# A change to a kernel

A Trainium2 kernel in raw Bass. Each change is traced through the code before it is run; then its result is given, and at the end why.

## The inputs

From the reference program:

~~~python
D_MODEL = 1024
BATCH = 1
SEQ = 256
DEPTH = 1
DEC_BATCH = 8
DEC_SEQ = 4
PAST_LEN = 2048
PAGE_SIZE = 128
N_META = 16
D_HG = D_MODEL // 2
HG_HEADS = 4
HG_DK = D_HG // HG_HEADS
HG_DV = D_HG // HG_HEADS
HG_CHUNK = 16
D_SSM = D_MODEL - D_HG
SSM_GROUP = 16
SSM_GROUPS = D_SSM // SSM_GROUP
SSM_STATE = 64
D_IN = 4 * D_HG + D_SSM
PEER_HEADS = 8
PEER_NKEYS = 128
PEER_EXPERTS = PEER_NKEYS * PEER_NKEYS
PEER_TOPK = 16
PEER_DHALF = 128
PEER_BLOCK = 256
DN_ALPHA = (2.0 * DEPTH) ** 0.25
DN_BETA = (8.0 * DEPTH) ** -0.25
LN_EPS = 1e-5
RMS_EPS = 1e-6
kernel_name = 'hymba_hgrn2_s5_peer_step'
F32 = jnp.float32
~~~

The reference program's inputs, by name, type and shape:

~~~text
x_prompt: float32 [1, 256, 1024]
x_sample: float32 [8, 4, 1024]
state_hgrn: float32 [1, 8, 4, 128, 128]
state_ssm_re: float32 [1, 8, 32, 64]
state_ssm_im: float32 [1, 8, 32, 64]
meta_tokens: float32 [16, 1024]
ln_emb_g: float32 [1024]
ln_emb_b: float32 [1024]
lb_logits: float32 [2, 512]
w_in: float32 [1, 1024, 2560]
b_in: float32 [1, 2560]
hg_norm_g: float32 [1, 512]
ssm_a_re: float32 [1, 32, 64]
ssm_a_im: float32 [1, 32, 64]
ssm_log_dt: float32 [1, 32]
ssm_b_re: float32 [1, 32, 64, 16]
ssm_b_im: float32 [1, 32, 64, 16]
ssm_c_re: float32 [1, 32, 16, 64]
ssm_c_im: float32 [1, 32, 16, 64]
ssm_d: float32 [1, 512]
w_glu: float32 [1, 512, 512]
b_glu: float32 [1, 512]
w_out: float32 [1, 1024, 1024]
ln1_g: float32 [1, 1024]
ln1_b: float32 [1, 1024]
peer_w_q: float32 [1, 1024, 2048]
peer_keys: float32 [1, 8, 2, 128, 128]
peer_u: float32 [1, 16384, 1024]
peer_v: float32 [1, 16384, 1024]
ln2_g: float32 [1, 1024]
ln2_b: float32 [1, 1024]
~~~

## The kernel

This version passes the check below. Parts that the changes do not touch are left out, as marked.

~~~python
from contextlib import ExitStack
import concourse.bass as bass
from concourse import mybir
from concourse.alu_op_type import AluOpType as ALU
ACT = mybir.ActivationFunctionType
F32 = mybir.dt.float32
F32R = mybir.dt.float32r
U8 = mybir.dt.uint8
U32 = mybir.dt.uint32
AX = mybir.AxisListType.X
P = 128
D = 1024
DC = D // P
META, SEQ, NB, NS = 16, 256, 8, 4
NPROMPT = META + SEQ
NSAMP = NB * NS
NT = NPROMPT + NSAMP
TILES = [(0, 128), (128, 128), (256, 48)]
T2P = 16
HEADS = 4
DHG = 512
NPAIR = 16
SC = 4
NCH = NT // SC
NCP = NPROMPT // SC
PH = 8
# ... lines 27 to 32 stand in the diff
LOWEST = -3.4028234663852886e38
# ... lines 34 to 39 left out
for _name, _n in (("bq", 4), ("bf", 4), ("bu", 4), ("bglu", 4), ("lb0", 4), ("lb1", 4), ("are", 16),
                  ("aim", 16), ("ldt", 16), ("d", 16), ("h0", 2 * NPAIR * NB)):
# ... lines 42 to 48 stand in the diff
        ARENA = 16512
        def at(name, first, shape, dt=F32):
            return nc.alloc_sbuf_tensor_at(name, shape, dt, offset=ARENA + 4 * first)
        def sem(name):
            return ctx.enter_context(nc.semaphore(name))
        bank = [ctx.enter_context(nc.psum_tensor(f"bank{i}", [P, 512], F32)) for i in range(8)]
# ... lines 55 to 64 stand in the diff
        pool_tmp = at("pool_tmp", 19872, [P, 4, 256])
        v_tok = at("v_tok", 17824, [P, 3, DHG])
        gate = at("gate", 19360, [P, 3, DHG])
        keysT = at("keysT", 17824, [P, 2 * PH, NK])
        toep = at("toep", 20896, [P, NPAIR, P])
        rows_ln1 = at("rows_ln1", 20896, [P, 2, D])
# ... lines 71 to 90 left out
        x_tok = at("x_tok", 36864, [P, 3, D])
        ident = at("ident", 39936, [P, P])
        iota = at("iota", 40064, [P, P])
# ... lines 94 to 112 left out
        store = at("store", 0, [P, NK, NP])
        xw = at("xw", 40192, [P, 2, DC, NP], F32R)
        raw = at("raw", 44800, [P, 4, D])
        parts = at("parts", 48896, [P, 4, 2, D // 2], F32R)
        idx_f = at("idx_f", 30688, [P, 3, 3, P])
        SPLIT = 80
# ... lines 119 to 125 left out
        tk_ab = at("tk_ab", 32480, [P, 2, 2, TOPK], U32)
# ... lines 127 to 139 stand in the diff
        y_t = at("y_t", 0, [P, DC, NT])
        rows_ln2 = at("rows_ln2", 2432, [P, 2, D])
# ... lines 142 to 150 left out
        stats = vec(36)
        mv = vec(6)
        rstd = vec(6)
        lbv = vec(24)
        rms = vec(12)
        JOBS = [("xT", t, i) for t in range(3) for i in range(2)]
# ... lines 157 to 163 left out
        for h in LEVELS:
            JOBS += [("att", h, t) for t in level_tiles(h)]
            if h == 0:
                JOBS += [("y", b) for b in range(3)]
        JOBS += [("kend", t) for t in range(3)]
# ... lines 169 to 178 stand in the diff
        ps_read = [sem(f"ps_read{i}") for i in range(8)]
# ... lines 180 to 191 stand in the diff
        masks_sem = sem("masks_sem")
# ... lines 193 to 199 left out
        rows1_sem = sem("rows1_sem")
        s0_sem = sem("s0_sem")
        out_sem = sem("out_sem")
        uv_landed = [sem(f"uv_landed{i}") for i in range(4)]
        dch, ach, pch = sem("vector_chain"), sem("scalar_chain"), sem("gpsimd_chain")
        ln_var = sem("ln_var")
        ln_std = sem("ln_std")
        x0_ready = sem("x0_ready")
# ... lines 208 to 239 left out
        glu_s = sem("glu_s")
        x1_ready = sem("x1_ready")
        xw_ready = sem("xw_ready")
# ... lines 243 to 245 left out
        hi_ready = sem("hi_ready")
        lo_ready = sem("lo_ready")
# ... lines 248 to 254 stand in the diff
        wlo_ready = sem("wlo_ready")
        zero_ready = sem("zero_ready")
        yT_ready = sem("yT_ready")
        yj_full = sem("yj_full")
        yj_read = sem("yj_read")
        rows2_sem = sem("rows2_sem")
        y_out_ready = sem("y_out_ready")
# ... lines 262 to 266 left out
            def link(ins):
                count[0] += 1
                ins.then_inc(s, 1)
                eng.wait_ge(s, count[0])
# ... lines 271 to 288 left out
        def mask(h, t):
# ... lines 290 to 292 left out
            else:
# ... lines 294 to 302 stand in the diff
        a_bar = (ar, ai)
# ... lines 304 to 318 stand in the diff
            def load_w(n):
                if n >= 2:
                    computed(sp, *W_LAST[n - 2])
                w, c0 = w_groups[n]
                sp.dma_start(w_ring[:, n % 2, :, :],
                             w[:, c0:c0 + 512].rearrange("(c p) e -> p c e", p=P)).then_inc(w_loaded[n % 2], 16)
# ... lines 325 to 327 left out
            sp.dma_start(rows_v[:, 0:2, :].rearrange("p a b -> p (a b)"),
                         rows_in[2, :].partition_broadcast(P)).then_inc(rowsv_sem, 16)
            sp.dma_start(rows_v[:, 2, :], rows_in[7, 0:DHG].partition_broadcast(P)).then_inc(rowsv_sem, 16)
# ... lines 331 to 350 left out
            for i in range(2):
                sp.dma_start(rows_ln1[:, i, :], rows_in[3 + i, :].partition_broadcast(P)).then_inc(rows1_sem, 16)
# ... lines 353 to 355 left out
            sp.dma_start(keysT[:, :, :], keys_t).then_inc(keys_sem, 16)
            sp.wait_ge(fins_ready, 1)
            sp.dma_start(ssm_out, fins[:, :, :, :].rearrange("p a b c -> p (a b c)")).then_inc(out_sem, 16)
            evacuated(sp, "S", 2)
            sp.dma_start(hg_prompt.rearrange("h k v -> k h v"), s_prompt[:, :, :]).then_inc(out_sem, 16)
# ... lines 361 to 378 stand in the diff
            sp.dma_start(y_prompt[0:112, :], x_tok[META:P, 0, :]).then_inc(out_sem, 16)
            sp.wait_ge(y_out_ready, 2)
            sp.dma_start(y_prompt[112:240, :], x_tok[:, 1, :]).then_inc(out_sem, 16)
            sp.wait_ge(y_out_ready, 3)
            sp.dma_start(y_prompt[240:256, :], x_tok[0:T2P, 2, :]).then_inc(out_sem, 16)
            sp.dma_start(y_sample, x_tok[T2P:48, 2, :]).then_inc(out_sem, 16)
            sp.wait_ge(out_sem, 16 * 14)
        @block.tensor
        def _(pe):
            def begin(*name):
                n = J[name]
                if n >= 8:
                    pe.wait_ge(ps_read[n % 8], n // 8)
                return bank[n % 8]
            mm = nc.tensor.matmul
# ... lines 394 to 398 left out
            def x_transposes(kind, t):
                t0, n = TILES[t]
                for i in range(2):
                    transposes((kind, t, i), [(x_tok[:n, t, (4 * i + c) * P:(4 * i + c + 1) * P], n)
                                              for c in range(4)])
# ... lines 404 to 407 left out
            def weights(n):
                pe.wait_ge(w_loaded[n % 2], 16 * (n // 2 + 1))
                return w_ring[:, n % 2, :, :]
# ... lines 411 to 528 left out
            for g in range(NB):
# ... lines 530 to 533 left out
                last.then_inc(ps_full, 1)
            pe.wait_ge(z_moved, 16 * 16)
            pe.wait_ge(wglu_sem, 16)
            for m in range(4):
                b = begin("glu", m)
                for c in range(4):
                    last = mm(b[:, 0:NT], wglu[:, c, m * P:(m + 1) * P],
                              z_t[:, c, :, :].rearrange("p j n -> p (j n)"), start=c == 0, stop=c == 3)
                last.then_inc(ps_full, 1)
# ... lines 543 to 623 stand in the diff
                for s in range(2):
# ... lines 625 to 631 stand in the diff
                                      skip_group_check=True)
                        if c % 4 == 3:
                            last.then_inc(parts_used, 1)
            pe.wait_ge(yT_ready, 1 + DC)
# ... lines 636 to 643 left out
        @block.scalar
# ... lines 645 to 652 stand in the diff
            A(mag, zr, ACT.Exp).then_inc(mag_ready, 1)
            act.wait_ge(lb_arg, 1)
            A(lbv[:, 0:8], lbv[:, 0:8], ACT.Exp).then_inc(lb_exp, 1)
            act.wait_ge(sin_arg, 1)
            A(sn, r_, ACT.Sin)
            A(cs, absr, ACT.Sin).then_inc(sin_ready, 1)
# ... lines 659 to 664 left out
            for m in range(4):
                computed(act, "u", m)
                b = bank_of("u", m)
                bias = col("bu")[:, m:m + 1]
# ... lines 669 to 722 left out
            A(rms[:, :], rms[:, :], ACT.Sqrt).then_inc(rms_ready, 1)
            for m in range(4):
                computed(act, "glu", m)
                b = bank_of("glu", m)
                readout(A(du[:, 4 * m:4 * m + 4, :].rearrange("p a n -> p (a n)"), b[:, 0:NT], ACT.Sigmoid,
                          bias=col("bglu")[:, m:m + 1]), "glu", m)
            for t, (t0, n) in enumerate(TILES):
# ... lines 730 to 827 stand in the diff
            link(V.tensor_tensor(zi, col("aim"), dt_, ALU.mult))
            link(V.tensor_scalar(kk_, zi, 0.15915494309189535, ROUND, ALU.mult, ALU.add))
            link(V.tensor_scalar(kk_, kk_, ROUND, None, ALU.subtract))
# ... lines 831 to 836 left out
            V.tensor_scalar(absr, t1, -1.0, 1.5707963267948966, ALU.mult, ALU.add).then_inc(sin_arg, 1)
            link(V.tensor_tensor(lbv[:, 20:24], col("lb0"), col("lb1"), ALU.max))
            V.tensor_tensor(lbv[:, 0:4], col("lb0"), lbv[:, 20:24], ALU.subtract)
            V.tensor_tensor(lbv[:, 4:8], col("lb1"), lbv[:, 20:24], ALU.subtract).then_inc(lb_arg, 1)
# ... lines 841 to 932 left out
                readout(V.tensor_tensor(gate[:n, t, :], bank_of("gate", t)[:n, :], rows_v[:n, 1, :], ALU.add),
                        "gate", t)
# ... lines 935 to 1008 left out
            for t, (t0, n) in enumerate(TILES):
# ... lines 1010 to 1012 left out
                V.tensor_tensor(o_tok[:n, t, :], o_tok[:n, t, :], gate[:n, t, :], ALU.mult).then_inc(og_ready, 1)
            for m in range(4):
                evacuated(dve, "glu", m)
                sg = du[:, 4 * m:4 * m + 4, :]
                V.tensor_tensor(ossm_t[:, m, 0:NPROMPT].rearrange("p (n j) -> p j n", j=SC),
# ... lines 1018 to 1033 stand in the diff
                    k = slice(8 * half, 8 * half + 8)
                    for s, v, ix in srcs:
# ... lines 1036 to 1039 left out
                    if half == 0:
                        link(last)
                        for s, v, ix in srcs:
# ... lines 1043 to 1049 stand in the diff
                    V.tensor_copy(tk_idxf[:n, :, :], tk_idx[:n, :, :])
                    link(V.tensor_tensor(tk_cand[:n, :, :, :],
                                         v[:, :, 0, :].unsqueeze(3).broadcast_to([n, 2, TOPK, TOPK]),
# ... lines 1053 to 1075 left out
            V.tensor_tensor(scv, scv, tk_sum[:, :].unsqueeze(2).broadcast_to([P, 24, TOPK]),
                            ALU.subtract).then_inc(tk_neg, 1)
            dve.wait_ge(tk_exp, 1)
            link(V.reduce_sum(tk_sum[:, :], scv, AX))
            link(V.reciprocal(tk_sum[:, :], tk_sum[:, :]))
            for t in range(3):
                V.tensor_tensor(idx_f[:, t, 2, :].rearrange("p (h k) -> p h k", k=TOPK), tk_sc[:, t, :, :],
# ... lines 1083 to 1121 stand in the diff
            for t, (t0, n) in enumerate(TILES):
                for i in range(2):
                    k = 2 * t + i
# ... lines 1125 to 1133 stand in the diff
            G = pool
            G.memset(w1[:, :, :, :, :, :].rearrange("p r a j g c -> p (r a j g c)"), 0.0).then_inc(zeroed, 1)
            G.memset(c_pow[:, :, :, :, :, :].rearrange("p r a t g c -> p (r a t g c)"), 0.0).then_inc(zeroed, 1)
            G.memset(toep[:, :, :].rearrange("p a s -> p (a s)"), 0.0).then_inc(zeroed, 1)
# ... lines 1138 to 1162 left out
            while size < NCP:
                done = 0
                count = min(size, NCP - size)
                while done < count:
                    n = min(14, count - done)
                    src = slice(done, done + n)
                    dst = slice(size + done, size + done + n)
# ... lines 1170 to 1179 left out
            G.memset(att[:, :, :, :].rearrange("p t h s -> p (t h s)"), 0.0).then_inc(zeroed, 1)
# ... lines 1181 to 1188 left out
            tot = pre[:, :, NPROMPT:NT].rearrange("p h (b j) -> p b h j", j=NS)[:, :, :, NS - 1:NS]
            for b in range(NB):
# ... lines 1191 to 1208 stand in the diff
           peer_u, peer_v, ln2_g, ln2_b):
    import numpy as np
    import concourse.bacc as bacc
    from concourse.bass_utils import run_bass_kernel_spmd
    def arr(a):
        return np.asarray(a)
# ... lines 1215 to 1232 left out
    rows = np.stack([arr(ln_emb_g), arr(ln_emb_b), b_in0[1024:2048], arr(ln1_g)[0], arr(ln1_b)[0],
# ... lines 1234 to 1237 left out
    last = [m & ((h < 4) | ((s < T2P) & (t < T2P))) for m, h in zip(full, (0, 1, 2, 4, 8))]
# ... lines 1239 to 1241 left out
    consts = np.concatenate([np.eye(P), np.tile(np.arange(P), (P, 1)), group[:, None] == np.arange(9)[None, :]],
                            axis=1).astype(np.float32)
# ... lines 1244 to 1252 stand in the diff
    outs = {"y_prompt": [SEQ, D], "y_sample": [NSAMP, D], "hg_prompt": [HEADS, P, P],
# ... lines 1254 to 1264 left out
~~~

## The check

Each version is built for the chip and then run in the instruction-level simulator with its race detector on. The run must end, and the outputs must be finite and agree with the reference within bounds. A version can fail by a data race, a semaphore race, a deadlock, NaN or inf, wrong values, a read of memory that it has not written, or a refusal by the build. The simulator fills memory that was never written with NaN and refuses most reads of bytes that still belong to an earlier tile.

## Change 1, to the kernel above

~~~diff
--- before.py
+++ after.py
@@ -27,6 +27,15 @@
 NK = 128
 TOPK = 16
 NP = NT - META
+PTILES = [(0, 128), (128, 128), (256, 32)]
+QB = 2 * PH
+U_ROUND = QB // 4
+V_ROUND = U_ROUND + NK // 4
+ROUNDS = V_ROUND + NK // 4
+V_HALF = 8 * V_ROUND
+BY_ACT = 4
+BY_VEC = 8 - BY_ACT
+BY_POOL = 2
 ALPHA = 2.0 ** 0.25
 LN_EPS = 1e-5
 RMS_EPS = 1e-6
@@ -42,7 +51,7 @@
     COLS[_name] = (sum(n for _, n in COLS.values()), _n)
 NCOLS = sum(n for _, n in COLS.values())
 def trunk(nc, x_prompt, x_sample, meta, state, cols_in, s5bc, rows_in, masks_in, consts_in,
-          w_in, w_glu, w_out, w_q, keys_t, uv,
+          w_in, w_glu, w_out, keys_t, blocks,
           y_prompt, y_sample, hg_prompt, hg_sample, ssm_out):
     ctx = ExitStack()
     with ctx:
@@ -55,10 +64,9 @@
         w_ring = at("w_ring", 0, [P, 2, DC, 512])
         x_t = at("x_t", 8192, [P, DC, NT])
         z_t = at("z_t", 8192, [P, 4, SC, NCH])
-        x1_t = at("x1_t", 8192, [P, DC, NT])
         c_pow = at("c_pow", 10656, [P, 2, NPAIR, 5, 2, 16])
         v_mask = at("v_mask", 10656, [48, 9, DHG])
-        q_peer = at("q_peer", 10656, [P, 2 * PH, NT])
+        q_peer = at("q_peer", 10656, [P, 2 * PH, NP])
         rows_v = at("rows_v", 15776, [P, 3, DHG])
         wglu = at("wglu", 15776, [P, 4, DHG])
         rows_emb = at("rows_emb", 17824, [P, 2, D])
@@ -127,13 +135,12 @@
         tk_abf = at("tk_abf", 32544, [P, 2, 2, TOPK])
         tk_cand = at("tk_cand", 32608, [P, 2, TOPK, TOPK])
         tk_eq = at("tk_eq", 33120, [P, 2, 2, TOPK, TOPK])
-        idx_t = at("idx_t", 40192, [P, 2, NT])
-        g_all = at("g_all", 40800, [P, NT])
-        g_hi = at("g_hi", 41104, [P, NT], F32R)
-        g_lo = at("g_lo", 41408, [P, NT])
-        hot1 = at("hot1", 41712, [P, 8, P], F32R)
-        hot_hi = at("hot_hi", 42736, [P, 8, P], F32R)
-        hot_lo = at("hot_lo", 43760, [P, 8, P], F32R)
+        idx_t = at("idx_t", 40192, [P, 3, NP])
+        hot1 = at("hot1", 41056, [P, 16, P])
+        hot2 = at("hot2", 43104, [P, 2, BY_VEC, P])
+        apart = at("apart", 44128, [P, BY_ACT, P])
+        hot_g = at("hot_g", 44800, [P, 16, P])
+        assert BY_VEC <= 4 and BY_ACT <= 5
         w_hi = at("w_hi", 40192, [P, 2, NP], F32R)
         w_lo = at("w_lo", 40768, [P, 2, NP], F32R)
         zero = at("zero", 41344, [P, 512])
@@ -169,10 +176,16 @@
         JOBS += [("o", 0), ("S", 0), ("o", 1), ("S", 1), ("o", 2), ("S", 2)]
         JOBS += [("Sb", b) for b in range(NB)]
         JOBS += [("glu", m) for m in range(4)] + [("oT", t) for t in range(3)]
-        JOBS += [("mix", t, i) for i in range(2) for t in range(3)]
-        JOBS += [("x1T", t, i) for t in range(3) for i in range(2)]
-        for g in range(4):
-            JOBS += [("Q", 4 * g + m) for m in range(4)] + [("sc", g, t) for t in range(3)]
+        for t in range(3):
+            JOBS += [("mix", t, i) for i in range(2)]
+            if t >= 1:
+                JOBS += [("x1T", t - 1, i) for i in range(2)]
+        JOBS += [("x1T", 2, i) for i in range(2)]
+        for m in range(QB):
+            JOBS += [("Q", m)]
+            if m % 4 == 0 and m > 0:
+                JOBS += [("sc", m // 4 - 1, t) for t in range(3)]
+        JOBS += [("sc", 3, t) for t in range(3)]
         J = {name: n for n, name in enumerate(JOBS)}
         assert len(J) == len(JOBS)
         ps_full = sem("ps_full")
@@ -180,12 +193,20 @@
         def bank_of(*name):
             return bank[J[name] % 8]
         def computed(eng, *name):
-            eng.wait_ge(ps_full, J[name] + 1)
+            if name[0] == "Q":
+                eng.wait_ge(parts_used, 4 + 2 * (name[1] + 1))
+            else:
+                eng.wait_ge(ps_full, sum(other[0] != "Q" for other in JOBS[:J[name] + 1]))
         def readout(ins, *name):
             ins.then_inc(ps_read[J[name] % 8], 1)
         def evacuated(eng, *name):
             eng.wait_ge(ps_read[J[name] % 8], J[name] // 8 + 1)
-        x_in = sem("x_in")
+        def x1_parts(t, i, a):
+            t0, n = TILES[t]
+            m = max(META - t0, 0)
+            return (bank_of("x1T", t, i)[:, 0:4 * n].rearrange("p (c n) -> p c n", n=n)[:, :, m:n],
+                    xw[:, a, 4 * i:4 * i + 4, t0 + m - META:t0 + n - META])
+        x_in = [sem(f"x_in{t}") for t in range(3)]
         cols_sem = sem("cols_sem")
         rows_sem = sem("rows_sem")
         consts_sem = sem("consts_sem")
@@ -248,7 +269,13 @@
         parts_used = sem("parts_used")
         gelu_done = sem("gelu_done")
         idxT_full = sem("idxT_full")
-        hot_ready = sem("hot_ready")
+        idxT_ready = sem("idxT_ready")
+        hot1_vec = sem("hot1_vec")
+        hot1_pool = sem("hot1_pool")
+        hot2_ready = sem("hot2_ready")
+        apart_ready = sem("apart_ready")
+        gate_act = sem("gate_act")
+        gate_pool = sem("gate_pool")
         hot_used = sem("hot_used")
         g_used = sem("g_used")
         whi_ready = sem("whi_ready")
@@ -294,9 +321,8 @@
                 m, w, n = masks[:48, 768 + k * 48:768 + (k + 1) * 48], 48, 48
             return m.unsqueeze(1).broadcast_to([n, HEADS, w])
         w_groups = [(w_in, 2048), (w_in, 512), (w_in, 0), (w_in, 1024), (w_in, 1536),
-                    (w_out, 0), (w_out, 512), (w_q, 0), (w_q, 512), (w_q, 1024), (w_q, 1536)]
-        W_LAST = [("u", 3), ("f", 3), ("q", 3), ("v", 2), ("gate", 2), ("mix", 2, 0), ("mix", 2, 1)]
-        W_LAST += [("Q", 4 * g + 3) for g in range(4)]
+                    (w_out, 0), (w_out, 512)]
+        W_LAST = [("u", 3), ("f", 3), ("q", 3), ("v", 2), ("gate", 2)]
         W_GROUP = {"u": 0, "f": 1, "q": 2, "v": 3, "gate": 4}
         (dt_, zr, zi, mag, sn, cs, ar, ai, kk_, r_, den, nr, t1, t2, cr, ci, p2r, p2i, a4r, a4i,
          m4, absr) = s5v
@@ -304,15 +330,15 @@
         block = ctx.enter_context(nc.Block())
         @block.sync
         def _(sp):
-            sp.dma_start(x_tok[0:META, 0, :], meta).then_inc(x_in, 16)
-            sp.dma_start(x_tok[META:P, 0, :], x_prompt[0:112, :]).then_inc(x_in, 16)
-            sp.dma_start(x_tok[:, 1, :], x_prompt[112:240, :]).then_inc(x_in, 16)
-            sp.dma_start(x_tok[0:T2P, 2, :], x_prompt[240:256, :]).then_inc(x_in, 16)
-            sp.dma_start(x_tok[T2P:48, 2, :], x_sample).then_inc(x_in, 16)
+            sp.dma_start(x_tok[0:META, 0, :], meta).then_inc(x_in[0], 16)
+            sp.dma_start(x_tok[META:P, 0, :], x_prompt[0:112, :]).then_inc(x_in[0], 16)
+            for i in range(2):
+                sp.dma_start(rows_emb[:, i, :], rows_in[i, :].partition_broadcast(P)).then_inc(rows_sem, 16)
+            sp.dma_start(x_tok[:, 1, :], x_prompt[112:240, :]).then_inc(x_in[1], 16)
+            sp.dma_start(x_tok[0:T2P, 2, :], x_prompt[240:256, :]).then_inc(x_in[2], 16)
+            sp.dma_start(x_tok[T2P:48, 2, :], x_sample).then_inc(x_in[2], 16)
             sp.dma_start(cols[:, :], cols_in).then_inc(cols_sem, 16)
             sp.dma_start(s5raw[:, :, :, :].rearrange("p a b c -> p (a b c)"), s5bc).then_inc(cols_sem, 16)
-            for i in range(2):
-                sp.dma_start(rows_emb[:, i, :], rows_in[i, :].partition_broadcast(P)).then_inc(rows_sem, 16)
             sp.dma_start(ident[:, :], consts_in[:, 0:P]).then_inc(consts_sem, 16)
             sp.dma_start(iota[:, :], consts_in[:, P:2 * P]).then_inc(consts_sem, 16)
             sp.dma_start(lane[:, :], consts_in[:, 2 * P:2 * P + 9]).then_inc(consts_sem, 16)
@@ -361,18 +387,21 @@
             for b in range(NB):
                 evacuated(sp, "Sb", b)
                 sp.dma_start(hg_sample[b].rearrange("h k v -> k h v"), s_samp[:, b, :, :]).then_inc(out_sem, 16)
-            for n in range(7, 11):
-                load_w(n)
             computed(sp, "mix", 2, 1)
             sp.wait_ge(out_sem, 16 * 10)
             for s in range(4):
-                sp.dma_start(raw[:, s, :], uv[s]).then_inc(uv_landed[s], 16)
-            with sp.Fori(0, 2 * NK // 4 - 1, 1) as i:
+                sp.dma_start(raw[:, s, :], blocks[s]).then_inc(uv_landed[s], 16)
+            def load_blocks(i):
                 for s in range(4):
                     sp.wait_ge(lo_ready, 8 * i + 2 * (s + 1))
-                    sp.dma_start(raw[:, s, :], uv[bass.ds(4 * i + (s + 4), 1)].squeeze(0)
+                    sp.dma_start(raw[:, s, :], blocks[bass.ds(4 * i + (s + 4), 1)].squeeze(0)
                                  ).then_inc(uv_landed[s], 16)
-            sp.wait_ge(parts_used, 4 * NK + 4)
+            with sp.Fori(0, V_ROUND, 1) as i:
+                load_blocks(i)
+            sp.wait_ge(zero_ready, 1)
+            with sp.Fori(V_ROUND, ROUNDS - 1, 1) as i:
+                load_blocks(i)
+            sp.wait_ge(parts_used, 8 * ROUNDS + 4)
             for i in range(2):
                 sp.dma_start(rows_ln2[:, i, :], rows_in[5 + i, :].partition_broadcast(P)).then_inc(rows2_sem, 16)
             sp.wait_ge(y_out_ready, 1)
@@ -543,81 +572,87 @@
             for t, (t0, n) in enumerate(TILES):
                 pe.wait_ge(og_ready, t + 1)
                 transposes(("oT", t), [(o_tok[:n, t, hd * P:(hd + 1) * P], n) for hd in range(HEADS)])
-            for i in range(2):
-                w = weights(5 + i)
-                for t, (t0, n) in enumerate(TILES):
-                    if i == 0:
-                        evacuated(pe, "oT", t)
-                    if i == 0 and t == 0:
-                        pe.wait_ge(glu_s, 4)
+            for t, (t0, n) in enumerate(TILES):
+                evacuated(pe, "oT", t)
+                if t == 0:
+                    pe.wait_ge(glu_s, 4)
+                for i in range(2):
+                    w = weights(5 + i)
                     b = begin("mix", t, i)
                     for c in range(DC):
                         src = ohg_t[:, c, t0:t0 + n] if c < 4 else ossm_t[:, c - 4, t0:t0 + n]
                         last = mm(b[:n, :], src, w[:, c, :], start=c == 0, stop=c == DC - 1)
                     last.then_inc(ps_full, 1)
-            for t in range(3):
-                pe.wait_ge(x1_ready, t + 1)
-                x_transposes("x1T", t)
+                if t >= 1:
+                    pe.wait_ge(x1_ready, t)
+                    x_transposes("x1T", t - 1)
+            pe.sem_inc(parts_used, 4)
+            pe.wait_ge(x1_ready, 3)
+            x_transposes("x1T", 2)
+            def block_product(b, half, low):
+                for c in range(DC):
+                    if c % 4 == 0:
+                        pe.wait_ge(lo_ready, low(c // 4))
+                    w = parts[:, (half + c // 4) % 4, :, (c % 4) * P:(c % 4 + 1) * P]
+                    for (a, x) in ((0, 0), (0, 1), (1, 0)):
+                        last = mm(b[:, 0:NP], w[:, a, :], xw[:, x, c, :],
+                                  start=(c == 0 and (a, x) == (0, 0)), stop=(c == DC - 1 and a == 1))
+                    if c % 4 == 3:
+                        last.then_inc(parts_used, 1)
             for t in range(3):
                 for i in range(2):
                     evacuated(pe, "x1T", t, i)
-            for g in range(4):
-                w = weights(7 + g)
-                for m in range(4):
-                    b = begin("Q", 4 * g + m)
-                    for c in range(DC):
-                        last = mm(b[:, 0:NT], w[:, c, m * P:(m + 1) * P], x1_t[:, c, :],
-                                  start=c == 0, stop=c == DC - 1)
-                    last.then_inc(ps_full, 1)
+            def key_products(g):
                 if g == 0:
                     pe.wait_ge(keys_sem, 16)
                 for m in range(4):
                     evacuated(pe, "Q", 4 * g + m)
-                for t, (t0, n) in enumerate(TILES):
+                for t, (t0, n) in enumerate(PTILES):
                     b = begin("sc", g, t)
                     for m in range(4):
                         last = mm(b[:n, m * P:(m + 1) * P], q_peer[:, 4 * g + m, t0:t0 + n],
                                   keysT[:, 4 * g + m, :], start=True, stop=True)
                     last.then_inc(ps_full, 1)
+            for m in range(QB):
+                block_product(begin("Q", m), 2 * m, lambda h: 2 * m + h + 1)
+                if m % 4 == 0 and m > 0:
+                    key_products(m // 4 - 1)
+            key_products(3)
             for k in range(8):
                 n = max(j for j in range(len(JOBS)) if j % 8 == k)
                 pe.wait_ge(ps_read[k], n // 8 + 1)
-            pe.wait_ge(xw_ready, 2)
-            pe.sem_inc(parts_used, 4)
             def u_blocks(i):
                 for s in range(4):
                     pe.wait_ge(gelu_done, 4 * i + (s + 1))
-                    for c in range(DC):
-                        if c % 4 == 0:
-                            pe.wait_ge(lo_ready, 8 * i + (2 * s + c // 4 + 1))
-                        w = parts[:, (2 * s + c // 4) % 4, :, (c % 4) * P:(c % 4 + 1) * P]
-                        for (a, x) in ((0, 0), (0, 1), (1, 0)):
-                            last = mm(bank[s][:, 0:NP], w[:, a, :], xw[:, x, c, :],
-                                      start=(c == 0 and (a, x) == (0, 0)), stop=(c == DC - 1 and a == 1))
-                        if c % 4 == 3:
-                            last.then_inc(parts_used, 1)
-            with pe.Fori(0, SPLIT // 4, 1) as i:
+                    block_product(bank[s], 2 * s, lambda h: 8 * i + (2 * s + h + 1))
+            with pe.Fori(U_ROUND, U_ROUND + SPLIT // 4, 1) as i:
                 u_blocks(i)
-            for t, (t0, n) in enumerate(TILES):
+            for t, (t0, n) in enumerate(PTILES):
                 pe.wait_ge(idx_ready, t + 1)
                 for a in range(3):
                     last = nc.tensor.transpose(bank[5 + t][:, a * n:(a + 1) * n], idx_f[:n, t, a, :], ident[:n, :n])
                 last.then_inc(idxT_full, 1)
-            with pe.Fori(SPLIT // 4, NK // 4, 1) as i:
+            with pe.Fori(U_ROUND + SPLIT // 4, V_ROUND, 1) as i:
                 u_blocks(i)
-            pe.wait_ge(gelu_done, NK + 4)
-            pe.sem_inc(hot_used, 8)
-            with pe.Fori(0, NP // 8, 1) as i:
-                for u in range(8):
-                    b = bank[3 + u // 4]
+            pe.wait_ge(gelu_done, 4 * V_ROUND + 4)
+            pe.sem_inc(hot_used, 16)
+            with pe.Fori(0, NP // 16, 1) as i:
+                for u in range(16):
+                    turn, v = u // 8, u % 8
                     if u % 4 == 0:
-                        pe.wait_ge(g_used, 2 * i + (u // 4 + 1))
-                    pe.wait_ge(hot_ready, 24 * i + 3 * (u + 1))
-                    mm(b[:, (u % 4) * P:(u % 4 + 1) * P], hot1[:, u, :], hot_hi[:, u, :], start=True, stop=False)
-                    mm(b[:, (u % 4) * P:(u % 4 + 1) * P], hot1[:, u, :], hot_lo[:, u, :], start=False,
-                       stop=True).then_inc(hot_used, 1)
+                        pe.wait_ge(g_used, 4 * i + (u // 4 + 1))
+                    if v < BY_POOL:
+                        pe.wait_ge(hot1_pool, 2 * BY_POOL * i + (BY_POOL * turn + v + 1))
+                    else:
+                        pe.wait_ge(hot1_vec, 2 * i + (turn + 1))
+                    if v < BY_ACT:
+                        pe.wait_ge(gate_act, 2 * BY_ACT * i + (BY_ACT * turn + v + 2))
+                    else:
+                        pe.wait_ge(gate_pool, 2 * i + (turn + 3))
+                    mm(bank[1 + u // 4][:, (u % 4) * P:(u % 4 + 1) * P], hot1[:, u, :], hot_g[:, u, :],
+                       start=True, stop=True).then_inc(hot_used, 1)
             pe.wait_ge(zero_ready, 1)
-            pe.wait_ge(g_used, 2 + NP // 4)
+            pe.wait_ge(g_used, 4 + NP // 4)
             for k in range(8):
                 mm(bank[k][:, 0:NP], zero[0:1, 0:P], zero[0:1, 0:NP], start=True, stop=False, skip_group_check=True)
             with pe.Fori(0, NK // 2, 1) as i:
@@ -625,7 +660,7 @@
                     pe.wait_ge(wlo_ready, 2 * i + (s + 1))
                     for c in range(DC):
                         if c % 4 == 0:
-                            pe.wait_ge(lo_ready, 4 * i + (2 * NK + 2 * s + c // 4 + 1))
+                            pe.wait_ge(lo_ready, 4 * i + (V_HALF + 2 * s + c // 4 + 1))
                         for (a, w) in ((0, w_hi), (0, w_lo), (1, w_hi)):
                             vv = parts[:, 2 * s + c // 4, a, (c % 4) * P:(c % 4 + 1) * P]
                             last = mm(bank[c][:, 0:NP], vv, w[:, s, :], start=False, stop=False,
@@ -645,8 +680,18 @@
         def _(act):
             link = chain(act, ach)
             A = nc.scalar.activation
-            act.wait_ge(ln_var, 1)
-            A(rstd[:, 3:6], rstd[:, 0:3], ACT.Sqrt).then_inc(ln_std, 1)
+            def deviation(k):
+                for t, (t0, n) in enumerate(TILES):
+                    act.wait_ge(ln_var, 3 * k + t + 1)
+                    A(rstd[:n, 3 + t:4 + t], rstd[:n, t:t + 1], ACT.Sqrt).then_inc(ln_std, 1)
+            def high_part(i, q):
+                s = q // 2
+                if q % 2 == 0:
+                    act.wait_ge(uv_landed[s % 4], 16 * i + 16 * (s // 4 + 1))
+                act.wait_ge(parts_used, 8 * i + (q + 1))
+                A(parts[:, q % 4, 0, :], raw[:, s % 4, (q % 2) * 512:(q % 2 + 1) * 512], ACT.Copy
+                  ).then_inc(hi_ready, 1)
+            deviation(0)
             act.wait_ge(cols_sem, 32)
             A(dt_, col("ldt"), ACT.Exp).then_inc(dt_ready, 1)
             act.wait_ge(zr_ready, 1)
@@ -730,98 +775,107 @@
                 computed(act, "oT", t)
                 readout(A(ohg_t[:, :, t0:t0 + n], bank_of("oT", t)[:, 0:4 * n].rearrange("p (h n) -> p h n", n=n),
                           ACT.Copy), "oT", t)
-            act.wait_ge(ln_var, 2)
-            A(rstd[:, 3:6], rstd[:, 0:3], ACT.Sqrt).then_inc(ln_std, 1)
+            deviation(1)
             for t, (t0, n) in enumerate(TILES):
                 for i in range(2):
+                    src, dst = x1_parts(t, i, 0)
                     computed(act, "x1T", t, i)
-                    readout(A(x1_t[:, 4 * i:4 * i + 4, t0:t0 + n],
-                              bank_of("x1T", t, i)[:, 0:4 * n].rearrange("p (c n) -> p c n", n=n), ACT.Copy),
-                            "x1T", t, i)
+                    A(dst, src, ACT.Copy).then_inc(xw_ready, 1)
+                if t == 1:
+                    for q in range(4):
+                        high_part(0, q)
             evacuated(act, "Sb", NB - 1)
             evacuated(act, "S", 2)
-            for g in range(4):
-                for m in range(4):
-                    computed(act, "Q", 4 * g + m)
-                    readout(A(q_peer[:, 4 * g + m, :], bank_of("Q", 4 * g + m)[:, 0:NT], ACT.Copy), "Q", 4 * g + m)
-                for t, (t0, n) in enumerate(TILES):
+            def read_scores(g):
+                for t, (t0, n) in enumerate(PTILES):
                     computed(act, "sc", g, t)
                     readout(A(scores[:n, t, 4 * g:4 * g + 4, :],
                               bank_of("sc", g, t)[:n, :].rearrange("p (m k) -> p m k", k=NK), ACT.Copy), "sc", g, t)
-            act.sem_inc(gelu_done, 4)
-            def high_part(i, q):
-                s = q // 2
-                if q % 2 == 0:
-                    act.wait_ge(uv_landed[s % 4], 16 * i + 16 * (s // 4 + 1))
-                act.wait_ge(parts_used, 8 * i + (q + 1))
-                A(parts[:, q % 4, 0, :], raw[:, s % 4, (q % 2) * 512:(q % 2 + 1) * 512], ACT.Copy
-                  ).then_inc(hi_ready, 1)
+            for m in range(QB):
+                high_part(m // 4, 2 * (m % 4) + 4)
+                high_part(m // 4, 2 * (m % 4) + 5)
+                computed(act, "Q", m)
+                readout(A(q_peer[:, m, :], bank_of("Q", m)[:, 0:NP], ACT.Copy), "Q", m)
+                if m % 4 == 0 and m > 0:
+                    read_scores(m // 4 - 1)
+            act.sem_inc(gelu_done, 4 + QB)
             def u_blocks(i):
                 for s in range(4):
                     high_part(i, 2 * s + 4)
                     high_part(i, 2 * s + 5)
                     act.wait_ge(parts_used, 8 * i + (2 * s + 6))
-                    A(store[:, bass.ds(4 * i + s, 1), :].squeeze(1), bank[s][:, 0:NP],
+                    A(store[:, bass.ds(4 * i + (s - QB), 1), :].squeeze(1), bank[s][:, 0:NP],
                       ACT.Gelu_apprx_tanh).then_inc(gelu_done, 1)
-            for q in range(4):
-                high_part(0, q)
-            with act.Fori(0, SPLIT // 4 - 4, 1) as i:
+            read_scores(3)
+            with act.Fori(U_ROUND, U_ROUND + SPLIT // 4 - 4, 1) as i:
                 u_blocks(i)
             act.wait_ge(tk_neg, 1)
             A(tk_sc[:, :, :, :], tk_sc[:, :, :, :], ACT.Exp).then_inc(tk_exp, 1)
-            with act.Fori(SPLIT // 4 - 4, SPLIT // 4, 1) as i:
+            with act.Fori(U_ROUND + SPLIT // 4 - 4, U_ROUND + SPLIT // 4, 1) as i:
                 u_blocks(i)
             act.wait_ge(idxT_full, 3)
-            with act.Fori(SPLIT // 4, NK // 4, 1) as i:
+            with act.Fori(U_ROUND + SPLIT // 4, V_ROUND, 1) as i:
                 u_blocks(i)
+            act.wait_ge(idxT_ready, 1)
+            act.sem_inc(gate_act, 1)
+            act.wait_ge(lo_ready, V_HALF + 4)
+            with act.Fori(0, NP // 16, 1) as i:
+                for turn in range(2):
+                    before = 2 * BY_ACT * i + BY_ACT * turn
+                    act.wait_ge(gate_act, before + 1)
+                    for v in range(BY_ACT):
+                        A(apart[:, v, :], iota[:, :], ACT.Abs, scale=-1.0,
+                          bias=idx_t[:, 1, bass.ds(16 * i + (8 * turn + v), 1)]).then_inc(apart_ready, 1)
+                    for v in range(BY_ACT):
+                        act.wait_ge(apart_ready, before + (v + 1))
+                        act.wait_ge(hot_used, 16 * i + (8 * turn + v + 1))
+                        A(hot_g[:, 8 * turn + v, :], apart[:, v, :], ACT.Relu, scale=-2.0,
+                          bias=idx_t[:, 2, bass.ds(16 * i + (8 * turn + v), 1)]).then_inc(gate_act, 1)
             act.wait_ge(zero_ready, 1)
             def w_high(i, s):
-                act.wait_ge(parts_used, 8 * i + (2 * NK + 2 * s + 2))
+                act.wait_ge(parts_used, 8 * i + (V_HALF + 2 * s + 2))
                 A(w_hi[:, s % 2, :], store[:, bass.ds(4 * i + s, 1), :].squeeze(1), ACT.Copy
                   ).then_inc(whi_ready, 1)
             w_high(0, 0)
             w_high(0, 1)
             with act.Fori(0, NK // 4 - 1, 1) as i:
                 for s in range(2, 6):
-                    high_part(i + NK // 4, 2 * s)
-                    high_part(i + NK // 4, 2 * s + 1)
+                    high_part(i + V_ROUND, 2 * s)
+                    high_part(i + V_ROUND, 2 * s + 1)
                     w_high(i, s)
             for s in range(2, 4):
-                high_part(2 * NK // 4 - 1, 2 * s)
-                high_part(2 * NK // 4 - 1, 2 * s + 1)
+                high_part(ROUNDS - 1, 2 * s)
+                high_part(ROUNDS - 1, 2 * s + 1)
                 w_high(NK // 4 - 1, s)
-            act.wait_ge(parts_used, 4 * NK + 4)
+            act.wait_ge(parts_used, 8 * ROUNDS + 4)
             act.wait_ge(yT_ready, 1)
             for c in range(0, DC, 2):
                 A(y_t[:, c, META:NT], bank[c][:, 0:NP], ACT.Copy).then_inc(yT_ready, 1)
-            act.wait_ge(ln_var, 3)
-            A(rstd[:, 3:6], rstd[:, 0:3], ACT.Sqrt).then_inc(ln_std, 1)
+            deviation(2)
         @block.vector
         def _(dve):
             link = chain(dve, dch)
             V = dve
-            def layer_norm(rows, k, ready):
-                for t, (t0, n) in enumerate(TILES):
-                    for i in range(2):
-                        last = V.bn_stats(stats[:n, 12 * t + 6 * i:12 * t + 6 * i + 6],
-                                          x_tok[:n, t, 512 * i:512 * (i + 1)])
-                    link(last)
-                    link(V.bn_aggr(mv[:n, 2 * t:2 * t + 2], stats[:n, 12 * t:12 * t + 12]))
-                    link(V.tensor_scalar(rstd[:n, t:t + 1], mv[:n, 2 * t + 1:2 * t + 2], LN_EPS, None, ALU.add))
-                V.tensor_copy(rstd[:, 3:6], rstd[:, 0:3]).then_inc(ln_var, 1)
-                dve.wait_ge(ln_std, k)
-                link(V.reciprocal(rstd[:, 3:6], rstd[:, 3:6]))
-                for t, (t0, n) in enumerate(TILES):
-                    x = x_tok[:n, t, :]
-                    link(V.tensor_scalar(x, x, mv[:n, 2 * t:2 * t + 1], rstd[:n, 3 + t:4 + t],
-                                         ALU.subtract, ALU.mult))
-                    link(V.tensor_tensor(x, x, rows[:n, 0, :], ALU.mult))
-                    V.tensor_tensor(x, x, rows[:n, 1, :], ALU.add).then_inc(ready, 1)
-            V.memset(rms[:, :], 1.0)
-            link(V.memset(rstd[:, :], 1.0))
-            dve.wait_ge(x_in, 80)
-            dve.wait_ge(rows_sem, 32)
-            layer_norm(rows_emb, 1, x0_ready)
+            def layer_norm(t, rows, k, rows_landed, ready):
+                n = TILES[t][1]
+                for i in range(2):
+                    last = V.bn_stats(stats[:n, 12 * t + 6 * i:12 * t + 6 * i + 6],
+                                      x_tok[:n, t, 512 * i:512 * (i + 1)])
+                link(last)
+                link(V.bn_aggr(mv[:n, 2 * t:2 * t + 2], stats[:n, 12 * t:12 * t + 12]))
+                V.tensor_scalar(rstd[:n, t:t + 1], mv[:n, 2 * t + 1:2 * t + 2], LN_EPS, None,
+                                ALU.add).then_inc(ln_var, 1)
+                dve.wait_ge(rows_landed, 32)
+                x = x_tok[:n, t, :]
+                link(V.scalar_tensor_tensor(x, x, mv[:n, 2 * t:2 * t + 1], rows[:n, 0, :], ALU.subtract, ALU.mult))
+                dve.wait_ge(ln_std, 3 * k + t + 1)
+                link(V.reciprocal(rstd[:n, 3 + t:4 + t], rstd[:n, 3 + t:4 + t]))
+                V.scalar_tensor_tensor(x, x, rstd[:n, 3 + t:4 + t], rows[:n, 1, :], ALU.mult,
+                                       ALU.add).then_inc(ready, 1)
+            link(V.memset(rms[:, :], 1.0))
+            for t in range(3):
+                dve.wait_ge(x_in[t], 16 if t == 1 else 32)
+                layer_norm(t, rows_emb, 0, rows_sem, x0_ready)
             dve.wait_ge(cols_sem, 32)
             dve.wait_ge(dt_ready, 1)
             V.tensor_tensor(zr, col("are"), dt_, ALU.mult).then_inc(zr_ready, 1)
@@ -1018,16 +1072,23 @@
                                 z_t[:, m, :, NB:NCH], sg[:, :, NB:NCH], ALU.mult)
                 V.tensor_tensor(ossm_t[:, m, NPROMPT:NT].rearrange("p (n j) -> p j n", j=SC),
                                 z_t[:, m, :, 0:NB], sg[:, :, 0:NB], ALU.mult).then_inc(glu_s, 1)
-            for i in range(2):
-                for t, (t0, n) in enumerate(TILES):
+            def x1_low(t):
+                for i in range(2):
+                    src, dst = x1_parts(t, i, 1)
+                    dve.wait_ge(xw_ready, 2 * t + i + 1)
+                    readout(V.tensor_tensor(dst, src, x1_parts(t, i, 0)[1].bitcast(F32), ALU.subtract), "x1T", t, i)
+            for t, (t0, n) in enumerate(TILES):
+                for i in range(2):
                     computed(dve, "mix", t, i)
                     xx = x_tok[:n, t, 512 * i:512 * (i + 1)]
                     readout(V.scalar_tensor_tensor(xx, xx, ALPHA, bank_of("mix", t, i)[:n, :], ALU.mult, ALU.add),
                             "mix", t, i)
-            for t in range(3):
-                evacuated(dve, "mix", t, 1)
-            dve.wait_ge(rows1_sem, 32)
-            layer_norm(rows_ln1, 2, x1_ready)
+                for i in range(2):
+                    evacuated(dve, "mix", t, i)
+                layer_norm(t, rows_ln1, 1, rows1_sem, x1_ready)
+                if t >= 1:
+                    x1_low(t - 1)
+            x1_low(2)
             link(V.memset(tk_sc[:, :, :, :], 0.0))
             def top16(n, srcs):
                 for half in range(2):
@@ -1043,7 +1104,7 @@
                             last = V.match_replace(s, v[:, k], s, LOWEST)
                     link(last)
             for g in range(4):
-                for t, (t0, n) in enumerate(TILES):
+                for t, (t0, n) in enumerate(PTILES):
                     evacuated(dve, "sc", g, t)
                     top16(n, [(scores[:n, t, 4 * g + m, :], tk_val[:n, m, :], tk_idx[:n, m, :]) for m in range(4)])
                     v = tk_val[:n, :, :].rearrange("p (h c) k -> p h c k", c=2)
@@ -1083,39 +1144,47 @@
                                 tk_sum[:, 8 * t:8 * t + 8].unsqueeze(2).broadcast_to([P, PH, TOPK]),
                                 ALU.mult).then_inc(idx_ready, 1)
             dve.wait_ge(idxT_full, 3)
-            dve.wait_ge(gelu_done, NK + 4)
-            for t, (t0, n) in enumerate(TILES):
-                b = bank[5 + t]
-                V.tensor_copy(idx_t[:, 0, t0:t0 + n], b[:, 0:n])
-                V.tensor_copy(idx_t[:, 1, t0:t0 + n], b[:, n:2 * n])
-                last = V.tensor_copy(g_all[:, t0:t0 + n], b[:, 2 * n:3 * n])
+            dve.wait_ge(gelu_done, 4 * V_ROUND + 4)
+            for t, (t0, n) in enumerate(PTILES):
+                last = V.tensor_copy(idx_t[:, :, t0:t0 + n],
+                                     bank[5 + t][:, 0:3 * n].rearrange("p (a n) -> p a n", n=n))
             link(last)
-            link(V.tensor_copy(g_hi[:, :], g_all[:, :]))
-            link(V.tensor_tensor(g_lo[:, :], g_all[:, :], g_hi[:, :].bitcast(F32), ALU.subtract))
-            V.sem_inc(g_used, 2)
-            g_hi32 = g_hi[:, :].bitcast(F32)
-            with V.Fori(0, NP // 8, 1) as i:
-                for u in range(8):
-                    dve.wait_ge(hot_used, 8 * i + (u + 1))
-                    tc = bass.ds(8 * i + (u + META), 1)
-                    V.tensor_scalar(hot1[:, u, :], iota[:, :], idx_t[:, 0, tc], None, ALU.is_equal).then_inc(hot_ready, 1)
-                    V.tensor_scalar(hot_hi[:, u, :], iota[:, :], idx_t[:, 1, tc], g_hi32[:, tc],
-                                    ALU.is_equal, ALU.mult).then_inc(hot_ready, 1)
-                    V.tensor_scalar(hot_lo[:, u, :], iota[:, :], idx_t[:, 1, tc], g_lo[:, tc],
-                                    ALU.is_equal, ALU.mult).then_inc(hot_ready, 1)
+            V.sem_inc(idxT_ready, 1)
+            V.sem_inc(g_used, 4)
+            def hots(i, turn):
+                k = 8 - BY_POOL
+                dve.wait_ge(hot_used, 16 * i + 8 * (turn + 1))
+                V.tensor_tensor(hot1[:, 8 * turn + BY_POOL:8 * turn + 8, :],
+                                iota[:, :].unsqueeze(1).broadcast_to([P, k, P]),
+                                idx_t[:, 0, bass.ds(16 * i + (8 * turn + BY_POOL), k)].unsqueeze(2)
+                                .broadcast_to([P, k, P]), ALU.is_equal).then_inc(hot1_vec, 1)
+                dve.wait_ge(gate_pool, 2 * i + (turn + 1))
+                V.tensor_tensor(hot2[:, turn, :, :], iota[:, :].unsqueeze(1).broadcast_to([P, BY_VEC, P]),
+                                idx_t[:, 1, bass.ds(16 * i + (8 * turn + BY_ACT), BY_VEC)].unsqueeze(2)
+                                .broadcast_to([P, BY_VEC, P]), ALU.is_equal).then_inc(hot2_ready, 1)
+            def scale_store(i, turn):
                 for k in range(2):
-                    dve.wait_ge(hot_used, 8 * i + (8 + 4 * (k + 1)))
-                    st = store[:, :, bass.ds(8 * i + 4 * k, 4)]
-                    V.tensor_tensor(st, st, bank[3 + k][:, :].rearrange("p (t j) -> p j t", j=NK),
+                    dve.wait_ge(hot_used, 16 * i + (16 + 8 * turn + 4 * (k + 1)))
+                    st = store[:, :, bass.ds(16 * i + (8 * turn + 4 * k), 4)]
+                    V.tensor_tensor(st, st, bank[1 + 2 * turn + k][:, :].rearrange("p (t j) -> p j t", j=NK),
                                     ALU.mult).then_inc(g_used, 1)
-            dve.wait_ge(g_used, 2 + NP // 4)
+            hots(0, 0)
+            with V.Fori(0, NP // 16 - 1, 1) as i:
+                hots(i, 1)
+                scale_store(i, 0)
+                hots(i + 1, 0)
+                scale_store(i, 1)
+            hots(NP // 16 - 1, 1)
+            scale_store(NP // 16 - 1, 0)
+            scale_store(NP // 16 - 1, 1)
+            dve.wait_ge(g_used, 4 + NP // 4)
             V.memset(zero[:, :], 0.0).then_inc(zero_ready, 1)
             with V.Fori(0, NK // 2, 1) as i:
                 for s in range(2):
                     dve.wait_ge(whi_ready, 2 * i + (s + 1))
                     V.tensor_tensor(w_lo[:, s, :], store[:, bass.ds(2 * i + s, 1), :].squeeze(1),
                                     w_hi[:, s, :].bitcast(F32), ALU.subtract).then_inc(wlo_ready, 1)
-            dve.wait_ge(parts_used, 4 * NK + 4)
+            dve.wait_ge(parts_used, 8 * ROUNDS + 4)
             V.memset(y_t[:, :, 0:META], 0.0).then_inc(yT_ready, 1)
             for c in range(1, DC, 2):
                 V.tensor_copy(y_t[:, c, META:NT], bank[c][:, 0:NP]).then_inc(yT_ready, 1)
@@ -1125,9 +1194,8 @@
                     dve.wait_ge(yj_full, k + 1)
                     xx = x_tok[:n, t, 512 * i:512 * (i + 1)]
                     V.scalar_tensor_tensor(xx, xx, ALPHA, bank[k][:n, :], ALU.mult, ALU.add).then_inc(yj_read, 1)
-            dve.wait_ge(yj_read, 6)
-            dve.wait_ge(rows2_sem, 32)
-            layer_norm(rows_ln2, 3, y_out_ready)
+                dve.wait_ge(yj_read, 2 * (t + 1))
+                layer_norm(t, rows_ln2, 2, rows2_sem, y_out_ready)
         @block.gpsimd
         def _(pool):
             link = chain(pool, pch)
@@ -1191,18 +1259,35 @@
                 last = G.tensor_tensor(s_samp[:, b, :, :], s_samp[:, b, :, :],
                                        tot[:, b, :, :].broadcast_to([P, HEADS, P]), ALU.mult)
             last.then_inc(s0_scaled, 1)
-            for t in range(3):
-                for i in range(2):
-                    evacuated(pool, "x1T", t, i)
-            G.tensor_copy(xw[:, 0, :, :], x1_t[:, :, META:NT]).then_inc(xw_ready, 1)
-            pool.wait_ge(xw_ready, 1)
-            G.tensor_tensor(xw[:, 1, :, :], x1_t[:, :, META:NT], xw[:, 0, :, :].bitcast(F32),
-                            ALU.subtract).then_inc(xw_ready, 1)
-            with pool.Fori(0, 2 * NK // 4, 1) as i:
+            def low_part(i, q):
+                pool.wait_ge(hi_ready, 8 * i + (q + 1))
+                G.tensor_tensor(parts[:, q % 4, 1, :], raw[:, q // 2 % 4, (q % 2) * 512:(q % 2 + 1) * 512],
+                                parts[:, q % 4, 0, :].bitcast(F32), ALU.subtract).then_inc(lo_ready, 1)
+            with pool.Fori(0, V_ROUND, 1) as i:
                 for q in range(8):
-                    pool.wait_ge(hi_ready, 8 * i + (q + 1))
-                    G.tensor_tensor(parts[:, q % 4, 1, :], raw[:, q // 2, (q % 2) * 512:(q % 2 + 1) * 512],
-                                    parts[:, q % 4, 0, :].bitcast(F32), ALU.subtract).then_inc(lo_ready, 1)
+                    low_part(i, q)
+            for q in range(4):
+                low_part(V_ROUND, q)
+            pool.wait_ge(idxT_ready, 1)
+            pool.wait_ge(lo_ready, V_HALF + 4)
+            pool.sem_inc(gate_pool, 2)
+            with pool.Fori(0, NP // 16, 1) as i:
+                for turn in range(2):
+                    for v in range(BY_POOL):
+                        pool.wait_ge(hot_used, 16 * i + (8 * turn + v + 1))
+                        G.tensor_scalar(hot1[:, 8 * turn + v, :], iota[:, :],
+                                        idx_t[:, 0, bass.ds(16 * i + (8 * turn + v), 1)], None,
+                                        ALU.is_equal).then_inc(hot1_pool, 1)
+                    pool.wait_ge(hot2_ready, 2 * i + (turn + 1))
+                    pool.wait_ge(hot_used, 16 * i + 8 * (turn + 1))
+                    G.tensor_tensor(hot_g[:, 8 * turn + BY_ACT:8 * turn + 8, :], hot2[:, turn, :, :],
+                                    idx_t[:, 2, bass.ds(16 * i + (8 * turn + BY_ACT), BY_VEC)].unsqueeze(2)
+                                    .broadcast_to([P, BY_VEC, P]), ALU.mult).then_inc(gate_pool, 1)
+            with pool.Fori(V_ROUND, ROUNDS - 1, 1) as i:
+                for q in range(4, 12):
+                    low_part(i, q)
+            for q in range(4, 8):
+                low_part(ROUNDS - 1, q)
 def kernel(x_prompt, x_sample, state_hgrn, state_ssm_re, state_ssm_im, meta_tokens, ln_emb_g, ln_emb_b,
            lb_logits, w_in, b_in, hg_norm_g, ssm_a_re, ssm_a_im, ssm_log_dt, ssm_b_re, ssm_b_im,
            ssm_c_re, ssm_c_im, ssm_d, w_glu, b_glu, w_out, ln1_g, ln1_b, peer_w_q, peer_keys,
@@ -1244,9 +1329,10 @@
     arrays = {
         "x_prompt": arr(x_prompt)[0], "x_sample": arr(x_sample).reshape(NSAMP, D), "meta": arr(meta_tokens),
         "state": arr(state_hgrn)[0], "cols": cols, "s5bc": s5bc, "rows": rows, "masks": masks, "consts": consts,
-        "w_in": arr(w_in)[0], "w_glu": arr(w_glu)[0], "w_out": arr(w_out)[0], "w_q": arr(peer_w_q)[0],
+        "w_in": arr(w_in)[0], "w_glu": arr(w_glu)[0], "w_out": arr(w_out)[0],
         "keys": arr(peer_keys)[0].reshape(2 * PH, NK, P).transpose(2, 0, 1),
-        "uv": np.concatenate([arr(peer_u)[0].reshape(NK, NK, DC, P).transpose(1, 3, 2, 0).reshape(NK, P, D),
+        "blocks": np.concatenate([arr(peer_w_q)[0].reshape(DC, P, QB, P).transpose(2, 1, 0, 3).reshape(QB, P, D),
+                              arr(peer_u)[0].reshape(NK, NK, DC, P).transpose(1, 3, 2, 0).reshape(NK, P, D),
                               arr(peer_v)[0].reshape(NK, NK, D).transpose(1, 0, 2)]),
     }
     arrays = {f"in_{k}": np.ascontiguousarray(a) for k, a in arrays.items()}
~~~

### Trace

1. The hunks, in order.
 - Constants: PTILES, QB=16, U_ROUND=4, V_ROUND=36, ROUNDS=68, V_HALF=288, BY_ACT=4, BY_VEC=4, BY_POOL=2.
 - Signature: `w_q` goes, `uv` becomes `blocks`.
 - Buffers: `x1_t` goes and `q_peer` shrinks; idx_t, hot1, hot2, apart and hot_g are laid over xw and raw.
 - JOBS: mix and x1T interleave by tile; Q and sc interleave.
 - `computed` counts Q on parts_used; `x1_parts` is new; x_in becomes three semaphores.
 - New semaphores for the hot phase; W_LAST is shortened.
 - sync: load order, block loads, a zero_ready gate.
 - tensor: tile-major mix, Q as block products, 16-deep hot phase.
 - scalar: `deviation`, xw high parts, Q and U rounds, gates by Abs and Relu.
 - vector: `layer_norm` per tile, `x1_low`, `hots`, `scale_store`.
 - gpsimd: xw work removed, low parts and hot work added.
 - host: the arrays.

2. Space. xw takes 2*8*288 = 4608 words, 40192 to 44800. idx_t is 864 words to 41056, hot1 2048 to 43104, hot2 1024 to 44128, apart 512 to 44640. hot_g is 44800 to 46848, which is raw slots 0 and 1. The highest end among the printed buffers is parts, 48896 + 4096 = 52992 words. In bytes, 16512 + 211968 = 228480, below 229376 (224 KiB). It fits.

3. First layer norm. The vector engine waits `x_in[t]` for 32, 16, 32, which matches two, one and two DMAs of 16 each. `layer_norm(0, ...)` raises ln_var to 1, then waits `ln_std` at 3*0+0+1 = 1. The scalar engine's `deviation(0)` waits ln_var 1, writes `rstd[:n, 3]` and raises ln_std to 1. Tiles 1 and 2 use 2 and 3 the same way. Nothing sits between the three vector calls that needs later scalar work, so this phase ends with ln_var = 3 and ln_std = 3. The algebra is ((x - mean)*g)*rstd + b, which is right, and the mean, the intermediate x and the reciprocal are linked before use.

4. Mix on the tensor engine. For t=0 both mix halves run. For t=1 both run, then `pe.wait_ge(x1_ready, t)` waits for 1 and x1T 0 is transposed. For t=2 mix runs, then x1_ready 2 and x1T 1; then x1_ready 3 and x1T 2. The JOBS order is mix 0, mix 1, x1T 0, mix 2, x1T 1, x1T 2, the same order, so ps_full counts agree.

5. Vector engine over the same span. The loop is: STT of the two halves, `evacuated(dve, "mix", t, i)`, `layer_norm(t, rows_ln1, 1, ...)`, then `if t >= 1: x1_low(t - 1)`.
 - t=0: ln_var becomes 4; the engine waits ln_std 4; x1_ready becomes 1.
 - t=1: ln_var becomes 5; it waits ln_std 5; x1_ready becomes 2. Then `x1_low(0)` runs `dve.wait_ge(xw_ready, 2 * t + i + 1)`, that is xw_ready >= 1.
 - t=2: only after that would ln_var become 6.

6. Who raises xw_ready? The removed gpsimd lines did before. In the new text it is `A(dst, src, ACT.Copy).then_inc(xw_ready, 1)` on the scalar engine, in the tile loop that follows `deviation(1)`. Can the scalar engine reach that loop with tile 2 still unnormalised?

7. `deviation(k)` is `for t, (t0, n) in enumerate(TILES): act.wait_ge(ln_var, 3 * k + t + 1)`. With k=1 it waits 4, then 5, then 6. The values 4 and 5 arrive from step 5, so ln_std reaches 5 and the vector engine passes tile 1. The wait for 6 needs the third `then_inc(ln_var, 1)` of the second norm, which is in `layer_norm(2, ...)`. On the vector engine that call stands behind `x1_low(0)`.

8. So the vector engine stands at xw_ready >= 1, and the scalar engine stands at ln_var >= 6 before its first xw_ready increment. Could a queue run past its wait? These are sequencer waits in the engines' own streams, and the Trainium skill's PSUM page gives the ScalarE and VectorE queues as strict FIFO. Could another line raise either semaphore? The printed ln_var increments are one per tile per norm, three calls, which fits the waits 3k+t+1 exactly. The printed xw_ready increments are the scalar ones only. Some tile-loop lines are left out, but the unchanged parts served an earlier scheme in which ln_var counted 1, 2, 3, so none of them can have added increments without breaking it. The cycle is closed by printed lines alone, on every schedule.

9. Would the tensor engine break the cycle? It finishes x1T 0 from x1_ready 1, and mix 2 needs only banks already read or awaiting x1T readouts. No tensor instruction raises ln_var or xw_ready. It ends at x1_ready 3 at the latest.

10. Remaining places, briefly.
 - gelu_done starts at 20; U block n waits 17+n, so reuse of bank s waits for the earlier gelu. The total is 148, which equals 4*V_ROUND+4.
 - hot_g overlays raw slots 0 and 1; the scalar and gpsimd writers wait lo_ready 292, and the reload of those slots waits zero_ready. This closes.
 - `x1_parts` maps the tiles to columns 0:112, 112:240 and 240:288, all of NP.
 - `x1_low` has one PSUM and one SBUF input, which the PSUM page allows.
 - Whether xw for tile 0 could be written while mix 2 still reads its operands is not traced here, and the addresses of ohg_t and ossm_t are in left-out lines, so this stays open. The stall comes before that write.

11. Operands for the build: Abs and Relu with an SBUF per-partition bias, broadcast `tensor_tensor` in SBUF, and GpSimd work that touches only SBUF. No refusal is visible.

12. Weighing: the cycle between `deviation(1)` and `x1_low(0)` is certain and comes before any block load or hot phase. Earlier phases run cleanly by the printed lines. The forecast is that the run stops with the vector engine waiting on xw_ready and the scalar engine waiting on ln_var, a deadlock.

Verdict before the run: it deadlocks (chance of passing: 3 in 100).

### Result

The version deadlocked.

~~~text
DeadlockException: Deadlock detected!
simulate(): machine quiescent with 15 timeline(s) still parked — deadlock:
  Core 0: ACT waits for DVE, DVE waits for ACT.
  The program has branches, so an instruction said to be still to come may never run.
  Core 0: ACT is stuck at I-2455 (Activation, kernel.py:686): ln_var (Sem134) is 5 and must be >= 6. DVE I-3745 (TensorSca
~~~

## Trying a fix

Steps 5 to 8 found it. ACT's line, ln_var 5 and must be >= 6, is the third wait of deviation(1); DVE, whose line is cut, stands at x1_low(0). Moving x1_low behind the loop lets ln_var reach 6 and keeps every xw write after mix 2.

~~~diff
--- before.py
+++ after.py
@@ -1087,7 +1087,6 @@
                     evacuated(dve, "mix", t, i)
                 layer_norm(t, rows_ln1, 1, rows1_sem, x1_ready)
-                if t >= 1:
-                    x1_low(t - 1)
-            x1_low(2)
+            for t in range(3):
+                x1_low(t)
             link(V.memset(tk_sc[:, :, :, :], 0.0))
             def top16(n, srcs):
~~~

The three norms now need only mix results and ln_std, so ln_var reaches 6 and ACT enters the x1T loop. Mix 2 and the later transposes reuse banks of jobs read before, so no new cycle appears. ACT's first xw write follows the readout of mix 2, which closes the overlay left open in step 10. The main risk is a second fault in the Q or hot phase that the stall hid. Chance of passing: 77 in 100.

The patched version passed the check.

The pass confirms that this cycle was the deadlock and that the simulator found no second fault behind it; the patched version was not run on a chip. The patch cures the fault: `x1_low(0)` loses its place between the tiles' norms, which it could not keep while the whole of `deviation(1)` stands before the first xw write. Splitting `deviation(1)` by tile inside the scalar loop is another place. The forecast's "need only mix results and ln_std" omits `dve.wait_ge(rows_landed, 32)`.

## Why change 1 failed

The rule is that two engines that each take their stream in order must not each hold the increment the other needs behind their own wait. The order of the waits comes from the code; that the engines keep it rests on the strict FIFO queues that step 8 cites.

Before the change one `ln_var` increment covered a whole norm, and gpsimd filled xw, so no tile of the norm waited on xw. The Trainium skill's page on debugging hangs lists unsatisfiable semaphore waits as a cause, so a chip would hang too (not run).

The trace in hindsight. Steps 5 to 8 decided it. Step 9 is partly false: "banks already read or awaiting x1T readouts". The two mix 2 jobs reuse the banks eight jobs back, those of ("oT", 1) and ("oT", 2), which `evacuated(pe, "oT", t)` already covers; no x1T readout is involved. Its conclusion stands.

Step 12's "before any block load" does not follow from the printed lines: the first four loads wait for `computed(sp, "mix", 2, 1)` and out_sem, not for xw, and by step 9 mix 2 still runs during the stall. The verdict does not depend on it.

Step 8 argued about left-out lines by inference; the message and the pass agree with it. Steps 2, 10 and 11 are borne out so far as the patched version built and passed.

The doubt in step 10, tile 0 of xw written while mix 2 reads, does not arise in the patched version. The scalar engine writes xw only after the third wait of `deviation(1)`, and the vector engine raises that count only after both readouts of mix 2. Whether the addresses overlap stays unknown, since they are in left-out lines; a repair that splits `deviation(1)` by tile would bring the question back.

To carry over. When a whole-tensor step is split into per-tile stages across two engines, list each engine's waits and increments in stream order, and check that no engine waits for a later tile's count before issuing the increment that the other needs to reach that tile.
